# A change to a kernel

A Trainium2 kernel in raw Bass. Each change is traced through the code before it is run; then its result is given, and at the end why.

## The inputs

From the reference program:

~~~python
D_MODEL = 1024
BATCH = 1
SEQ = 512
DEPTH = 1
DEC_BATCH = 8
DEC_SEQ = 1
PAST_LEN = 1024
PAGE_SIZE = 128
HEAD_DIM = 64
HEADS_PER_GROUP = 4
ATTN_GROUPS = ((128, 1), (512, 4), (2048, 16))
N_GROUPS = 3
N_ATTN_HEADS = HEADS_PER_GROUP * N_GROUPS
ATTN_WIDTH = N_ATTN_HEADS * HEAD_DIM
ATTN_OUT_WIDTH = HEADS_PER_GROUP * HEAD_DIM
BAND_BLOCK = 128
CONV_WIDTH = D_MODEL // 2
CONV_K = 3
N_EXPERT_GROUPS = 4
EXPERTS_PER_GROUP = 8
N_EXPERTS = N_EXPERT_GROUPS * EXPERTS_PER_GROUP
TOP_K_IN_GROUP = 2
EXPERT_FF = D_MODEL // 4
IN_COLS = 3 * ATTN_WIDTH + 3 * CONV_WIDTH + 2 * D_MODEL
RMS_EPS = 1e-6
kernel_name = 'hybrid_dilated_shortconv_hmoe_step'
_drawn_inputs = setup_inputs
def setup_inputs(seed: int = 0) -> dict:
    key = jax.random.key(seed)
    ks = jax.random.split(key, 28)
    def nrm(k, shape, scale):
        return scale * jax.random.normal(k, shape, jnp.float32)
    def kv_shape(window):
        return (DEPTH, DEC_BATCH, min(window, PAST_LEN), 2, HEADS_PER_GROUP, HEAD_DIM)
    return {
        'x_prompt': nrm(ks[0], (BATCH, SEQ, D_MODEL), 1.0),
        'x_sample': nrm(ks[1], (DEC_BATCH, DEC_SEQ, D_MODEL), 1.0),
        'cache_kv_w128': nrm(ks[2], kv_shape(ATTN_GROUPS[0][0]), 1.0),
        'cache_kv_w512': nrm(ks[3], kv_shape(ATTN_GROUPS[1][0]), 1.0),
        'cache_kv_w2048': nrm(ks[4], kv_shape(ATTN_GROUPS[2][0]), 1.0),
        'cache_conv': nrm(ks[5], (DEPTH, DEC_BATCH, CONV_K - 1, CONV_WIDTH), 1.0),
        'c_prompt': nrm(ks[6], (BATCH, D_MODEL), 1.0),
        'c_sample': nrm(ks[7], (DEC_BATCH, D_MODEL), 1.0),
        'g_mix': 1.0 + nrm(ks[8], (DEPTH, D_MODEL), 0.02),
        'w_ada': nrm(ks[9], (DEPTH, D_MODEL, 6 * D_MODEL), 0.5 * D_MODEL ** -0.5),
        'b_ada': nrm(ks[10], (DEPTH, 6 * D_MODEL), 0.02),
        'w_in': nrm(ks[11], (DEPTH, D_MODEL, IN_COLS), D_MODEL ** -0.5),
        'conv_w': nrm(ks[12], (DEPTH, CONV_K, CONV_WIDTH), CONV_K ** -0.5),
        'w_pa': nrm(ks[13], (DEPTH, ATTN_OUT_WIDTH, D_MODEL), ATTN_OUT_WIDTH ** -0.5),
        'w_pb': nrm(ks[14], (DEPTH, CONV_WIDTH, D_MODEL), CONV_WIDTH ** -0.5),
        'w_o': nrm(ks[15], (DEPTH, D_MODEL, D_MODEL), D_MODEL ** -0.5),
        'g_ffn': 1.0 + nrm(ks[16], (DEPTH, D_MODEL), 0.02),
        'w_router_group': nrm(ks[17], (DEPTH, D_MODEL, N_EXPERT_GROUPS), D_MODEL ** -0.5),
        'b_router_group': nrm(ks[18], (DEPTH, N_EXPERT_GROUPS), 0.01),
        'w_router_expert': nrm(ks[19], (DEPTH, D_MODEL, N_EXPERTS), D_MODEL ** -0.5),
        'b_router_expert': nrm(ks[20], (DEPTH, N_EXPERTS), 0.01),
        'w_gate_e': nrm(ks[21], (DEPTH, N_EXPERTS, D_MODEL, EXPERT_FF), D_MODEL ** -0.5),
        'w_up_e': nrm(ks[22], (DEPTH, N_EXPERTS, D_MODEL, EXPERT_FF), D_MODEL ** -0.5),
        'w_down_e': nrm(ks[23], (DEPTH, N_EXPERTS, EXPERT_FF, D_MODEL), EXPERT_FF ** -0.5),
        'g_final': 1.0 + nrm(ks[24], (D_MODEL,), 0.02),
    }
def setup_inputs(seed=0):
    import zlib
    import numpy as np
    out = dict(_drawn_inputs(seed))
    spreads = {}
    factors = {'cache_kv_w128': 4.087,
     'cache_kv_w512': 2.921,
     'g_ffn': 4.638,
     'b_router_group': 8.0,
     'b_router_expert': 8.0,
     'g_final': 2.814}
    for name, (base, spread) in spreads.items():
        noise = np.random.default_rng([zlib.crc32(name.encode()), seed]).standard_normal(out[name].shape)
        drawn = base * np.exp(spread * noise) if base else spread * noise
        out[name] = __import__('jax').numpy.asarray(drawn.astype(out[name].dtype))
    for name, factor in factors.items():
        out[name] = (out[name] * factor).astype(out[name].dtype)
    return out
~~~

## The kernel

This version passes the check below. Parts that the changes do not touch are left out, as marked.

~~~python
from contextlib import ExitStack
import numpy as np
import concourse.bass as bass
from concourse import mybir
F32 = mybir.dt.float32
F32R = mybir.dt.float32r
I32 = mybir.dt.int32
U32 = mybir.dt.uint32
ALU = mybir.AluOpType
ACT = mybir.ActivationFunctionType
AX = mybir.AxisListType
P = 128
D = 1024
KD = D // P
TP = 512
TS = 8
T = TP + TS
NB = TP // P
HALF = T // 2
# ... lines 20 to 28 left out
NG, EG = 4, 8
NE = NG * EG
# ... lines 31 to 36 left out
R = 64
RBITS = R.bit_length() - 1
OVER = 2 * T // (R + 1)
# ... lines 40 to 71 left out
def positions(ap, g, q, n=1):
    if g == 0:
        return ap[..., q * P:(q + n) * P]
    return ap[..., q:TP:DIL[1]]
def hybrid_step(nc, x_prompt, x_sample, kv0, kv1, kv2, cache_conv, c_prompt, c_sample, g_mix, w_ada, b_ada, w_in,
# ... lines 77 to 79 left out
    with ctx:
# ... lines 81 to 84 left out
        for name, n in (("SPLIT", 4 * D + 2 * KD * T), ("RING", WRING * D), ("UC", CF * (T + 2)), ("YC", CF * T),
                        ("CACHE", 6 * D), ("CT", T), ("VTOK", 5 * AW), ("X", 5 * D), ("M", 8 * D + 512),
                        ("QK", 2 * AT * T), ("SMALL", 3984)):
            layout[name] = at
            at += n
        with nc.sbuf_tensor("w_parts", [P, 2, 2, KD, P], F32R) as w_parts, \
                nc.sbuf_tensor("h_parts", [P, 2, KD, T], F32R) as h_parts:
            pass
        near = layout["X"]
        arena = ctx.enter_context(nc.sbuf_tensor("arena", [P, near], F32))
# ... lines 95 to 105 left out
        attnT = cube(region("X", 0, 2 * T), 2)
# ... lines 107 to 111 left out
        highest = region("QK", 0, TP, H)
        rden = region("QK", 3 * 512, TP)
# ... lines 114 to 121 left out
        mod_p = cube(region("M", 0, 4 * D), 4)
        mod_s = cube(region("M", 4 * D, 4 * D, TS), 4)
        gffn_b = region("UC", 0, D)
        ring = region("RING", 0, WRING * D).rearrange("p (s k n) -> p s k n", s=WRING, k=KD)
        uT = cube(region("UC", 0, CF * (T + 2)), CF)
        yT = cube(region("YC", 0, CF * T), CF)
        cgate = region("CT", 0, T)
# ... lines 129 to 135 left out
        h_tmp = cube(region("VTOK", D, 3 * TP), 3)
        hs_tmp = cube(region("VTOK", D + 3 * TP, KD * TS), KD)
        vtok = cube(region("VTOK", 0, 5 * AW), 5)
        vst = cube(region("X", 5 * AW, 2 * T), 2)
        crow = region("QK", 4 * D, D, 1 + TS)
        wo0_at = layout["VTOK"] + 5 * AW - 4 * D
        wo = [cube(arena[:, wo0_at:wo0_at + 4 * D], KD), cube(region("SPLIT", 0, 4 * D), KD)]
# ... lines 143 to 146 left out
        qT = cube(region("QK", 0, AT * T), AT)
        kT = cube(region("QK", AT * T, AT * T), AT)
        mergedT = cube(region("QK", 0, KD * T), KD)
        sig = cube(region("QK", KD * T, 4 * T), 4)
        h2t = cube(region("QK", KD * T, 2 * D), 2)
# ... lines 152 to 167 left out
        h2T = cube(region("SPLIT", 22 * D, D), KD)
        hg = cube(region("SPLIT", 2 * D, 2 * D), EUN)
        qk_work = 2 * AT * T - 2928
# ... lines 171 to 205 left out
        wrt = cube(take(KD * 36), KD)
# ... lines 207 to 213 left out
        rbias = etake(NG + NE)
# ... lines 215 to 225 left out
        member = cube(etake(5 * NE), 5)
        past = cube(etake(6 * NE), 6)
# ... lines 228 to 236 left out
        upper = region("M", 8 * D, P)
        ones = region("M", 8 * D + P, P)
# ... lines 239 to 243 left out
        def ltake(n):
            late[0] += n
            assert late[0] <= KD * T, late[0]
# ... lines 247 to 251 left out
        before = etake(NE)
# ... lines 253 to 271 left out
        ps = [ctx.enter_context(nc.psum_tensor(f"bank{i}", [P, 512], F32)) for i in range(8)]
        q_d = nc.dram_tensor("q_scratch", [TS, AW], F32).ap()
        mod_d = nc.dram_tensor("mod_scratch", [1 + TS, 6 * D], F32).ap()
        x_d = nc.dram_tensor("x_scratch", [T, D], F32).ap()
        h_d = nc.dram_tensor("h_scratch", [2 * T, D // 2], F32).ap()
        y_d = nc.dram_tensor("y_scratch", [4 * T, D // 2], F32).ap()
# ... lines 278 to 288 left out
        s_wo1 = [sem(f"s_wo1_{i}") for i in range(2)]
# ... lines 290 to 308 left out
        s_gfu = sem("s_gfu")
# ... lines 310 to 317 left out
        s_modr = sem("s_modr")
# ... lines 319 to 327 left out
        s_cp = sem("s_cp")
# ... lines 329 to 352 left out
        s_mrg = sem("s_mrg")
        s_wom = [sem(f"s_wom{i}") for i in range(2)]
# ... lines 355 to 359 left out
        s_h2c = sem("s_h2c")
        s_rt = sem("s_rt")
        s_const = sem("s_const")
        s_rb = sem("s_rb")
        s_mem = sem("s_mem")
        s_rank = sem("s_rank")
# ... lines 366 to 400 left out
        s_dve = sem("s_dve")
        s_pool = sem("s_pool")
        plan, batches = [], []
        halves = [(n, s) for n in range(NQKV, NEARLY) for s in range(2)]
        hc = [0]
        def more_halves(k, last=NCONV):
            while k and hc[0] < len(halves) and halves[hc[0]][0] < last:
                plan.append(("half", *halves[hc[0]]))
# ... lines 409 to 419 left out
        for i in range(NS):
# ... lines 421 to 423 left out
            batches.append(("p", i))
# ... lines 425 to 435 left out
        plan.append(("turn_u", len(batches)))
        batches.append(("u",))
        QB, PT, PV = (2, 3, 4, 5), (5, 6, 2), (3, 4)
        RB = [(4 if i == 0 else i - 1) for i in range(5)]
# ... lines 440 to 454 left out
        def _(sp):
# ... lines 456 to 470 left out
            for n in range(1, len(ORDER)):
# ... lines 472 to 484 left out
                if n == NCONV + 6:
                    sp.wait_ge(s_pv, NS)
                    sp.wait_ge(s_ustw, 32)
                    sp.dma_start(wo[0].rearrange("p k n -> p (k n)"), w_o[0]).then_inc(s_wo, 16)
                    sp.dma_start(wrt.rearrange("p k n -> p (k n)"), w_router).then_inc(s_wr, 16)
                    sp.dma_start(rbias, b_router.to_broadcast([P, NG + NE])).then_inc(s_rb, 16)
            for part in range(2):
                sp.wait_ge(s_half, 2 * (len(ORDER) - 1 + part))
                mine = slice(2 * D * part, 2 * D * (part + 1))
                sp.dma_start(wo[1].rearrange("p k n -> p (k n)")[:, mine], w_o[1][:, mine]).then_inc(s_wo1[part], 16)
            sp.wait_ge(s_proj, KD)
            for i in RB:
                sp.dma_start(x[0:rows[i], i], xp_v[i] if i < 4 else xs_v).then_inc(s_x[i], 16)
            sp.wait_ge(s_mrg, KD)
            sp.wait_ge(s_gfu, 1)
            def load_gate_up(e, slot, half):
                s1 = w_gate_up[e] if isinstance(e, int) else w_gate_up[bass.ds(e, 1)].rearrange("o j p n -> (o j) p n")
                sp.dma_start(gu_at[slot][half], s1[half]).then_inc(s_eg[slot], 16)
# ... lines 503 to 506 left out
            for e in range(3):
                for half in range(2):
                    load_gate_up(e, e, half)
# ... lines 510 to 513 left out
            def keep_x(n):
                i = RB[n]
# ... lines 516 to 519 left out
            sp.wait_ge(s_wom[1], 5)
            for half in range(2):
                load_gate_up(3, 3, half)
# ... lines 523 to 531 left out
            for half in range(2):
                load_gate_up(5, 5, half)
                load_down(5, 5, half)
            for e in range(SLOTS, NE):
                sp.wait_ge(s_gu, e - SLOTS + 1)
                for half in range(2):
                    load_gate_up(e, e % SLOTS, half)
# ... lines 539 to 555 left out
            sp.dma_start(y_s, y4[TP:T]).then_inc(s_yk[4], 16)
            for i in range(4):
                sp.dma_start(yk[:, i], y4[i * P:(i + 1) * P]).then_inc(s_yk[i], 16)
                if i == 0:
                    sp.dma_start(gfin_b, g_final.rearrange("(o d) -> o d", o=1).to_broadcast([P, D])).then_inc(s_gf, 16)
# ... lines 561 to 565 left out
        def _(pool):
# ... lines 567 to 571 left out
            def link(ins):
                own[0] += 1
                ins.then_inc(s_pool, 1)
                pool.wait_ge(s_pool, own[0])
# ... lines 576 to 579 left out
            pool.engine_nop().then_inc(s_ident, 1)
# ... lines 581 to 601 left out
            pool.engine_nop().then_inc(s_bias, 1)
# ... lines 603 to 624 left out
            pool.engine_nop().then_inc(s_bias, 1)
# ... lines 626 to 634 left out
            for g in range(G):
                if g:
                    pool.wait_ge(s_kqp, g)
                pool.dma_start(qb.rearrange("p (b f) -> p b f", b=TS),
                               q_d[:, g * OW:(g + 1) * OW].rearrange("(o b) f -> o b f", o=1)
                               .to_broadcast([P, TS, OW])).then_inc(s_qr, 16)
# ... lines 641 to 644 left out
            link(pool.engine_nop())
# ... lines 646 to 649 left out
            pool.engine_nop().then_inc(s_bias, 1)
# ... lines 651 to 657 left out
            pool.dma_start(mod_p, md[0:1].to_broadcast([P, 4, D])).then_inc(s_modr, 16)
            pool.dma_start(mod_s, md[1:1 + TS]).then_inc(s_modr, 16)
            pool.wait_ge(s_cp, len(batches))
            pool.dma_start(gffn_b, g_ffn.to_broadcast([P, D])).then_inc(s_modr, 16)
# ... lines 662 to 667 left out
            pool.iota(iota_g.rearrange("p (i g) -> p i g", g=NG), pattern=[[0, EG], [1, NG]], base=0,
                      channel_multiplier=0, **f)
            pool.iota(slot_i.rearrange("p (j s) -> p j s", j=2), pattern=[[0, 2], [1, R]], base=0,
# ... lines 671 to 674 left out
            pool.memset(upper, 1.0)
            pool.memset(ones, 1.0)
            pool.memset(past[:, 0], 0.0)
            pool.memset(member[:, 4], 0.0)
# ... lines 679 to 683 left out
            link(pool.affine_select(out=first_row, in_=first_row, compare_op=ALU.is_ge, fill=SKIP + 1.0, base=R - 1,
                                    pattern=[[0, 1]], channel_multiplier=-1))
            link(pool.affine_select(out=upper, in_=upper, compare_op=ALU.is_gt, fill=0.0, base=0,
                                    pattern=[[1, P]], channel_multiplier=-1))
            pool.engine_nop().then_inc(s_const, 1)
            for n, i in enumerate(RB):
# ... lines 690 to 692 left out
                pool.dma_start(dst, h2t[0:rows[i], n % 2]).then_inc(s_h2w[n % 2], 16)
            pool.wait_ge(s_wom[1], 5)
# ... lines 695 to 698 left out
            last_read, last_written = pool.to_reg(2 * T - 1), pool.to_reg(4 * T - 1)
# ... lines 700 to 708 left out
                return kept[:, j:j + 1]
            def gather(e, j):
                apart(s_t, e - EUN + 1)
                ix = index_of(e, j, 0, gi, s_gx)
                pool.indirect_dma_start(out=hg[:, j], out_offset=None, in_=h_d,
                                        in_offset=bass.IndirectOffsetOnAxis(ap=ix, axis=0),
                                        bounds_check=last_read, oob_is_err=False).then_inc(s_hg[j], 16)
            def scatter(e, j):
                ix = index_of(e, j, 1, si, s_sx)
                apart(s_ye, e + 1)
                pool.indirect_dma_start(out=y_d, out_offset=bass.IndirectOffsetOnAxis(ap=ix, axis=0),
                                        in_=ys[:, j], in_offset=None, bounds_check=last_written, oob_is_err=False
                                        ).then_inc(s_sc[j], 16)
            for e in range(EUN):
                gather(e, e)
            for e in range(NE):
                if e + EUN < NE:
                    gather(e + EUN, e % EUN)
                scatter(e, e % EUN)
            for j in range(EUN):
                pool.wait_ge(s_sc[j], 16 * (NE // EUN))
            pool.wait_ge(s_over, 1)
            n_over = pool.value_load(nover[0:1, 0:1], min_val=0, max_val=OVER)
            with pool.If(n_over > 0):
                with pool.Fori(0, n_over) as o:
                    apart(s_ye, o + NE)
                    gather(o + NE, 0)
                    scatter(o + NE, 0)
                    apart(s_sc[0], 16 * o + (16 * (NE // EUN) + 16))
            pool.engine_nop().then_inc(s_moe, 1)
            for n, i in enumerate(TAIL):
                inverse_root(10 + n, i)
        def copy_h2(act, n):
            r = rows[RB[n]]
            for c in range(2):
                act.wait_ge(s_h2T, 2 * n + c + 1)
                if n and c == 0:
                    act.wait_ge(s_rt, n)
                act.activation(h2T[:, 4 * c:4 * c + 4, 0:r],
                               ps[6 + c][:].rearrange("p (k t) -> p k t", k=4)[:, :, 0:r], ACT.Copy).then_inc(s_h2c, 1)
        @block.scalar
        def _(act):
            act.dma_start(crow[0:1], c_prompt).then_inc(s_c, 16)
            act.dma_start(crow[1:1 + TS], c_sample).then_inc(s_c, 16)
            act.dma_start(ccrow[0:2 * TS], cache_conv[0].rearrange("b j c -> (b j) c")).then_inc(s_c, 16)
            act.dma_start(ccrow[2 * TS:2 * TS + 3], conv_w[0]).then_inc(s_c, 16)
            act.dma_start(g8, g_mix.rearrange("o (k p) -> (o k) p", p=P)).then_inc(s_c, 16)
            act.wait_ge(s_c, 16 * 5)
            act.activation(crow, crow, ACT.Silu).then_inc(s_csilu, 1)
            act.wait_ge(s_bz, 1)
            for j in range(4):
                src = b_ada[0].rearrange("(g j n) -> j g n", g=3, j=4)[j:j + 1]
                act.dma_start(ada_bias[32 * j:32 * j + 1 + TS].rearrange("p (g s) n -> p g (s n)", g=3),
                              src.to_broadcast([1 + TS, 3, 512])).then_inc(s_bada, 16)
            for i in range(5):
                act.wait_ge(s_x[i], 16)
                at_least(act, s_sq, i)
                act.activation(region("VTOK", 0, D, rows[i]),
                               x[0:rows[i], i], ACT.Square, accum_out=ssq[0:rows[i], i:i + 1]).then_inc(s_sq, 1)
            def split(n):
                if n < len(ORDER):
                    act.wait_ge(s_win[n % WRING], 16 * (n // WRING + 1))
                    at_least(act, s_half, 2 * (n - 1))
                    act.activation(w_parts[:, n % 2, 0], ring[:, n % WRING], ACT.Copy).then_inc(s_whi, 1)
            def feature(n, s):
# ... lines 774 to 779 left out
                src = ps[s][:, 0:HALF]
                span = slice(s * HALF, (s + 1) * HALF)
                if kind in "vkq":
# ... lines 783 to 785 left out
                    act.activation(dst[:, span], src, ACT.Copy).then_inc(s_feat, 1)
                elif kind == "c":
                    if f:
                        act.wait_ge(s_u, 2 * f)
                    act.activation(cgate[:, span], src, ACT.Copy).then_inc(s_cg, 1)
                elif kind in ("ga", "gb"):
                    if n == NCONV and s == 0:
                        act.wait_ge(s_qk, NPAIR)
                    if f >= 2 and s == 0:
                        act.wait_ge(s_mrg, f - 1)
                    dst = sig[:, (0 if kind == "ga" else 2) + f % 2]
                    act.activation(dst[:, span], src, ACT.Sigmoid).then_inc(s_sig, 1)
            split(0)
            act.wait_ge(s_mod, 1)
            for k in range(KD):
# ... lines 801 to 803 left out
                for dst in (h_tmp[:, k % 3], h_parts[:, 0, k, 0:TP])[0:2 - k % 2]:
# ... lines 805 to 812 left out
            for what, *a in plan:
                if what == "half":
# ... lines 815 to 820 left out
                elif what in ("turn", "turn_u"):
# ... lines 822 to 830 left out
                    ins.then_inc(s_cp, 1)
# ... lines 832 to 847 left out
            for n, i in enumerate(RB):
# ... lines 849 to 851 left out
                for c, total in enumerate((ssq, mx)):
                    half = slice(512 * c, 512 * (c + 1))
                    act.wait_ge(s_x2, 2 * n + c + 1)
                    act.activation(h2t[0:r, n % 2, half], x[0:r, i, half], ACT.Square, scale=1.0 / 32.0,
# ... lines 856 to 885 left out
        def _(dve):
            own = [0]
            def link(ins):
                own[0] += 1
                ins.then_inc(s_dve, 1)
                dve.wait_ge(s_dve, own[0])
# ... lines 892 to 922 left out
            for j in range(2):
                m = modT[:, :, 64 + 32 * j:64 + 32 * j + 1 + TS]
                ins = dve.scalar_tensor_tensor(out=m, in0=m, scalar=1.0,
                                               in1=gmixT[:, 4 * j:4 * j + 4].unsqueeze(2).to_broadcast([P, 4, 1 + TS]),
                                               op0=ALU.add, op1=ALU.mult)
            link(ins)
            dve.engine_nop().then_inc(s_mod, 1)
# ... lines 930 to 935 left out
            link(dve.tensor_copy(h_parts[:, 0, :, TP:T], hs_tmp))
            dve.tensor_tensor(h_parts[:, 1, :, TP:T], hs_tmp, h_parts[:, 0, :, TP:T], ALU.subtract).then_inc(s_hD, 1)
            for k in range(KD):
                dve.wait_ge(s_hA, k + 1)
                if k % 2:
                    link(dve.tensor_copy(h_parts[:, 0, k, 0:TP], h_tmp[:, k % 3]))
                dve.tensor_tensor(h_parts[:, 1, k, 0:TP], h_tmp[:, k % 3], h_parts[:, 0, k, 0:TP], ALU.subtract
# ... lines 943 to 960 left out
            def feature(n, s):
                kind, _, f = ORDER[n]
                span = slice(s * HALF, (s + 1) * HALF)
                src = ps[s][:, 0:HALF]
                if s == 0:
                    split(n + 1)
                if kind == "u":
                    dve.wait_ge(s_half, 2 * n + s + 1)
                    dve.wait_ge(s_cg, 2 * f + s + 1)
                    dve.tensor_tensor(uT[:, f, 2 + s * HALF:2 + (s + 1) * HALF], src, cgate[:, span],
# ... lines 971 to 974 left out
                elif kind == "b":
                    dve.wait_ge(s_half, 2 * n + s + 1)
                    dve.tensor_tensor(yT[:, f, span], src, yT[:, f, span], ALU.mult).then_inc(s_yb, 1)
            def conv(f):
                tap = [ccT[:, f, 2 * TS + j:2 * TS + j + 1] for j in range(3)]
                for dst, src in ((yT[:, f, 0:TP], [uT[:, f, j:j + TP] for j in range(3)]),
                                 (yT[:, f, TP:T], [ccT[:, f, 0:2 * TS:2], ccT[:, f, 1:2 * TS:2],
                                                   uT[:, f, TP + 2:T + 2]])):
                    link(dve.tensor_scalar(dst, src[0], tap[0], None, ALU.mult))
                    for j in (1, 2):
                        link(dve.scalar_tensor_tensor(out=dst, in0=src[j], scalar=tap[j], in1=dst, op0=ALU.mult,
                                                      op1=ALU.add))
            flatS = scS[:, :, 0:323]
            for what, *a in plan:
                if what == "half":
# ... lines 990 to 1027 left out
                elif what == "qs":
# ... lines 1029 to 1035 left out
                    if g == G - 1:
# ... lines 1037 to 1039 left out
                        dve.tensor_tensor(flatS, flatS, m4[:, 0:4].unsqueeze(2).to_broadcast([TS, H, 323]),
                                          ALU.subtract).then_inc(s_qneg, 1)
                elif what == "pv" and a[0] % 4 == 3:
                    h = SHEETS[a[0]][0]
                    p0 = DH * (h % 2)
                    bank = ps[PV[h % 2]]
                    dve.wait_ge(s_pv, a[0] + 1)
                    link(dve.reciprocal(rden[p0:p0 + DH], bank[DH - p0:2 * DH - p0, :]))
                    dve.tensor_tensor(attnT[p0:p0 + DH, h // 2, 0:TP], bank[p0:p0 + DH, :], rden[p0:p0 + DH], ALU.mult
                                      ).then_inc(s_o, 1)
                if what == "norm_s":
                    dve.wait_ge(s_qexp, 1)
                    link(dve.tensor_reduce(m4[:, 4:8], flatS, AX.X, ALU.add))
                    link(dve.reciprocal(m4[:, 8:12], m4[:, 4:8]))
                    dve.tensor_tensor(flatS, flatS, m4[:, 8:12].unsqueeze(2).to_broadcast([TS, H, 323]),
                                      ALU.mult).then_inc(s_smp, 1)
                    dve.wait_ge(s_smp, 1)
                    own_p = scS[:, :, 320:323].rearrange("p h g -> p g h").unsqueeze(3).to_broadcast([TS, G, H, DH])
                    own_v = vtok[0:TS, NB]
                    link(dve.tensor_tensor(own_v.rearrange("p (g h d) -> p g h d", g=G, h=H),
                                           own_v.rearrange("p (g h d) -> p g h d", g=G, h=H), own_p, ALU.mult))
                    dve.tensor_reduce(selfs, own_v.rearrange("p (g f) -> p f g", g=G), AX.X, ALU.add
                                      ).then_inc(s_self, 1)
                elif what == "pv_s":
                    dve.wait_ge(s_smpv, 1)
                    link(dve.tensor_tensor(o_all, cube(ps[7][:], TS), own_b.unsqueeze(2).to_broadcast([P, TS, DH]),
                                           ALU.mult))
                    dve.tensor_reduce(o_own, o_all.rearrange("p b d -> p d b"), AX.X, ALU.add).then_inc(s_own, 1)
                elif what == "join_s":
                    dve.wait_ge(s_join, 1)
                    dve.tensor_copy(attnT[:, :, TP:T], cube(ps[7][:, 0:2 * TS], 2)).then_inc(s_smo, 1)
            for f in range(KD):
# ... lines 1072 to 1077 stand in the diff
                    span = slice(s * HALF, (s + 1) * HALF)
                    sa, sb_ = sig[:, f % 2, span], sig[:, 2 + f % 2, span]
                    dve.tensor_tensor(sa, ps[2 + s][:, 0:HALF], sa, ALU.mult)
# ... lines 1081 to 1094 stand in the diff
                i = RB[n]
                r = rows[i]
                if n == 0:
                    dve.wait_ge(s_const, 1)
                    dve.wait_ge(s_rb, 16)
                dve.wait_ge(s_rt, n + 1)
                lg = lgt[0:r, i]
                link(dve.tensor_tensor(lg[:, 0:NG + NE], ps[0][0:r, 64 * n:64 * n + 36], rbias[0:r], ALU.add))
                link(dve.max(g_top[0:r, i], lg[:, NE:NV]))
                link(dve.max_index(g_ix[0:r], g_top[0:r, i], lg[:, NE:NV]))
                link(dve.tensor_copy(g_f[0:r], g_ix[0:r, 0:1]))
                link(dve.tensor_scalar(outside[0:r], iota_g[0:r], g_f[0:r], -BIG, ALU.not_equal, ALU.mult))
                link(dve.tensor_tensor(inside[0:r], lg[:, 0:NE], outside[0:r], ALU.add))
                link(dve.max(v_top[0:r, i], inside[0:r]))
                link(dve.max_index(e_ix[0:r], v_top[0:r, i], inside[0:r]))
                link(dve.tensor_copy(e_f[0:r, i], e_ix[0:r, 0:2]))
                link(dve.tensor_tensor(ohe[0:r, i], iota_e[0:r, 0:NE].unsqueeze(1).to_broadcast([r, 2, NE]),
                                       wide(e_f[0:r, i], NE), ALU.is_equal))
                dve.tensor_tensor(member[0:r, i], ohe[0:r, i, 0], ohe[0:r, i, 1], ALU.add).then_inc(s_mem, 1)
                dve.wait_ge(s_mem, n + 1)
                link(dve.tensor_tensor(past[:, n + 1], past[:, n], member[:, i], ALU.add))
                link(dve.tensor_tensor(oh_rows[0:r, i], ohe[0:r, i].unsqueeze(2).to_broadcast([r, 2, 2, NE]),
                                       wide(rows_of[0:r, i], NE), ALU.mult))
            def place(n):
                i = RB[n]
                r = rows[i]
                dve.wait_ge(s_rank, n + 1)
                link(dve.tensor_tensor(at_rank[0:r], ohe[0:r, i],
                                       ps[1][0:r, NE * n:NE * n + NE].unsqueeze(1).to_broadcast([r, 2, NE]), ALU.mult))
                link(dve.tensor_reduce(rk[0:r, i], at_rank[0:r], AX.X, ALU.add))
                dve.tensor_tensor(oh_slot[0:r, i], slot_i[0:r].unsqueeze(1).to_broadcast([r, 2, P]),
                                  wide(rk[0:r, i], P), ALU.is_equal).then_inc(s_ohs, 1)
            for n, i in enumerate(RB):
                r = rows[i]
                md = mod_p if i < 4 else mod_s
                h2 = h2t[0:r, n % 2]
                if n >= 2:
                    dve.wait_ge(s_h2w[n % 2], 16 * (n // 2))
                    dve.wait_ge(s_h2T, 2 * (n - 1))
                if n == 0:
                    dve.wait_ge(s_mrg, KD)
                for c in range(2):
# ... lines 1137 to 1153 stand in the diff
                dve.wait_ge(s_rstd, 5 + n + 1)
                for c in range(2):
                    half = slice(512 * c, 512 * (c + 1))
# ... lines 1157 to 1162 stand in the diff
            link(dve.tensor_tensor(ex[:, 20:25].unsqueeze(2), v_top[:, :, 1:2], v_top[:, :, 0:1], ALU.subtract))
            dve.engine_nop().then_inc(s_ex, 1)
            place(4)
            dve.wait_ge(s_pick, 1)
            dve.tensor_scalar(lists[:, :, 0:NE], cube(ps[4][:, 0:2 * NE], 2), first_row, None, ALU.add
                              ).then_inc(s_lists, 1)
            dve.tensor_scalar(per_slot[:, 0, 0:NE], ps[4][:, 0:NE], 2.0 * TP - SKIP - 0.5, None, ALU.is_lt)
            dve.tensor_scalar(per_slot[:, 1, 0:NE], ps[4][:, 0:NE], 2.0 * TP - SKIP - 0.5, None, ALU.is_gt)
            dve.wait_ge(s_exp2, 1)
            link(dve.tensor_reduce(ptop, ex[:, 0:20].rearrange("p (t g) -> p t g", t=5), AX.X, ALU.add))
            link(dve.scalar_tensor_tensor(out=wk[:, :, 0], in0=ex[:, 20:25], scalar=1.0, in1=ptop, op0=ALU.add,
                                          op1=ALU.mult))
            link(dve.reciprocal(wk[:, :, 0], wk[:, :, 0]))
            link(dve.tensor_tensor(wk[:, :, 1], ex[:, 20:25], wk[:, :, 0], ALU.mult))
            dve.tensor_tensor(oh_w, ohe, wide(wk, NE), ALU.mult).then_inc(s_ohw, 1)
            def extra_tiles():
                link(dve.tensor_copy(count, ps[7][:, 0:NE]))
                link(dve.tensor_scalar(extra_i, count, float(R - 1), None, ALU.add))
                link(dve.tensor_scalar(extra_i, extra_i, RBITS, None, ALU.arith_shift_right))
                link(dve.tensor_scalar(extra, extra_i, -1.0, None, ALU.add))
                link(dve.tensor_scalar(extra, extra, 0.0, None, ALU.max))
                link(dve.tensor_tensor_scan(upto, extra, extra, 0.0, ALU.add, ALU.bypass))
                link(dve.tensor_tensor(before, upto, extra, ALU.subtract))
            def extra_places():
                link(dve.tensor_tensor(at_tile, ohe, before.unsqueeze(1).unsqueeze(1).to_broadcast([P, 5, 2, NE]),
                                       ALU.mult))
                link(dve.tensor_reduce(bk, at_tile, AX.X, ALU.add))
                link(dve.tensor_copy(rank_i, rk))
                link(dve.tensor_scalar(rank_i, rank_i, R - 1, None, ALU.bitwise_and))
                link(dve.tensor_copy(slotk, rank_i))
                link(dve.tensor_tensor(turns, rk, slotk, ALU.subtract))
                link(dve.tensor_scalar(turns, turns, 1.0 / R, None, ALU.mult))
            def extra_rows():
# ... lines 1196 to 1198 left out
                link(dve.tensor_tensor(ov_tile, iota_e[:, 0:OVER].unsqueeze(1).unsqueeze(1)
                                       .to_broadcast([P, 5, 2, OVER]), wide(tilek, OVER), ALU.is_equal))
                dve.tensor_tensor(ov_slot, slot_i.unsqueeze(1).unsqueeze(1).to_broadcast([P, 5, 2, P]), wide(slotk, P),
# ... lines 1202 to 1205 left out
                dve.engine_nop().then_inc(s_ov, 1)
            def extra_lists():
                link(dve.tensor_tensor(owner_c[0:1], upto[0:1].unsqueeze(1).to_broadcast([1, OVER, NE]),
                                       iota_e[0:1, 0:OVER].unsqueeze(2).to_broadcast([1, OVER, NE]), ALU.is_le))
# ... lines 1210 to 1216 left out
                dve.tensor_scalar(per_slot[:, 0, NE:NTILE], got[:, 0:OVER], 2.0 * TP - SKIP - 0.5, None, ALU.is_lt)
                dve.tensor_scalar(per_slot[:, 1, NE:NTILE], got[:, 0:OVER], 2.0 * TP - SKIP - 0.5, None, ALU.is_gt)
                link(dve.tensor_copy(per_slot[:, 2, NE:NTILE], got[:, 2 * OVER:3 * OVER]))
                dve.engine_nop().then_inc(s_over, 1)
# ... lines 1221 to 1272 left out
            def summed(n):
                i = TAIL[n]
                if i == 4:
                    dve.wait_ge(s_yk[4], 16)
                    link(dve.tensor_tensor(y_s[:, 0], y_s[:, 0], y_s[:, 1], ALU.add))
                    link(dve.tensor_tensor(y_s[:, 0], y_s[:, 0], mod_s[:, 3], ALU.mult))
# ... lines 1279 to 1305 left out
        def _(pe):
# ... lines 1307 to 1315 left out
            def ada_step(a):
# ... lines 1317 to 1321 left out
                for k in (first, first + 1):
                    if a == 3 and k > first:
                        pe.wait_ge(s_ada_end, 16)
                    for j in range(4):
                        ins = pe.matmul(ps[6 + g % 2][32 * j:32 * j + 32, :], cvec[:, k],
                                        w[:, k - first, 512 * j:512 * j + 512],
                                        start=(k == 0), stop=(k == KD - 1), skip_group_check=True)
# ... lines 1329 to 1374 left out
            def half(n, s):
# ... lines 1376 to 1385 left out
            def to_rows(n):
# ... lines 1387 to 1389 left out
                src = {"v": vst[:, n % 2], "k": kT[:, f], "q": qT[:, f]}[kind]
                if kind != "q":
                    for b in range(NB):
                        pe.transpose(ps[2 + 2 * (n % 2)][:, b * P:(b + 1) * P],
                                     positions(src, f // 2 if kind == "v" else 0, b), idn)
                pe.transpose(ps[3 + 2 * (n % 2)][0:TS, 0:P], src[:, TP:T], idn).then_inc(s_tokT, 1)
            for n in range(NQKV):
                if n:
                    for s in range(2):
                        half(n, s)
# ... lines 1400 to 1404 left out
            for what, *a in plan:
                if what == "half":
                    half(*a)
                elif what == "qk":
# ... lines 1409 to 1411 left out
                    for g, q, k, off, n in sheet_blocks(PAIRS[j][0] % 4):
                        for b in range(2):
                            half_rows = slice(DH * b, DH * b + DH)
                            ins = pe.matmul(ps[QB[2 * (j % 2) + b]][:, off:off + n],
                                            positions(qT[half_rows, 2 * g + f0], g, q),
                                            positions(kT[half_rows, 2 * g + f0], g, k, n // P), start=True, stop=True,
                                            skip_group_check=True)
# ... lines 1419 to 1453 left out
                elif what in ("turn", "turn_u"):
                    i = a[0]
                    bank = ps[PT[i % 3]]
                    at_least(pe, s_cp, i - 2)
# ... lines 1458 to 1461 left out
                    else:
                        pe.wait_ge(s_u, 2 * CF)
                        for f in range(CF):
                            ins = pe.transpose(bank[0:2 + TS, f * P:(f + 1) * P], uT[:, f, TP:T + 2], idn)
                    ins.then_inc(s_pT, 1)
                elif what == "pv":
# ... lines 1468 to 1471 left out
                    pe.wait_ge(s_cp, i + 1)
                    if i % 4 == 0:
                        at_least(pe, s_o, h - 1)
                    for c, (g, q, k) in enumerate(CHUNKS[i % 4]):
                        moving = probT[:, i % 3, c * P:(c + 1) * P]
                        first, last = i % 4 == 0 and c == 0, i % 4 == 3 and c == 3
                        pe.matmul(positions(bank[p0:p0 + DH, :], g, q),
                                  vtok[:, k, g * OW + h * DH:g * OW + (h + 1) * DH], moving, start=first, stop=last,
                                  skip_group_check=True)
                        ins = pe.matmul(positions(bank[DH - p0:2 * DH - p0, :], g, q), ones_v, moving, start=first,
                                        stop=last, skip_group_check=True)
                    ins.then_inc(s_pv, 1)
                elif what == "pv_s":
                    pe.wait_ge(s_smc, 1)
                    pe.wait_ge(s_val, 16 * G)
                    for g in range(G):
                        n = KEYS[g]
                        val = cache[0:n, g].rearrange("p (b h d) -> p b h d", b=TS, h=H)
                        for h in range(H):
                            ins = pe.matmul(ps[7][32 * h:32 * h + 32, :], smT[0:n, g * H + h], val[:, :, h],
                                            start=(g == 0), stop=(g == G - 1), skip_group_check=True)
                    ins.then_inc(s_smpv, 1)
                elif what == "join_s":
                    pe.wait_ge(s_own, 1)
                    pe.wait_ge(s_self, 1)
                    for c in range(2):
                        pe.matmul(ps[7][:, c * TS:(c + 1) * TS], selfs[:, c * P:(c + 1) * P], idn[0:TS, 0:TS],
                                  start=(c == 0), stop=False, skip_group_check=True)
                    for h in range(H):
                        c, p0 = h // 2, DH * (h % 2)
                        ins = pe.matmul(ps[7][p0:p0 + DH, c * TS:(c + 1) * TS], o_own, idn[:, 32 * h:32 * h + TS],
                                        start=False, stop=True, skip_group_check=True)
                    ins.then_inc(s_join, 1)
            pe.wait_ge(s_wp, 32)
            pe.wait_ge(s_smo, 1)
            pe.wait_ge(s_cp, len(batches))
            pe.wait_ge(s_o, H)
            for f in range(KD):
                for n in (NCONV + 2 * f, NCONV + 2 * f + 1):
                    if n >= NEARLY:
                        for s in range(2):
                            half(n, s)
                if f:
                    pe.wait_ge(s_mrg, f)
                for s in range(2):
                    span = slice(s * HALF, (s + 1) * HALF)
                    for c in range(2):
                        pe.matmul(ps[2 + s][:, 0:HALF], wpa[:, c, f * P:(f + 1) * P], attnT[:, c, span],
                                  start=(c == 0), stop=(c == 1))
                    for c in range(CF):
# ... lines 1522 to 1528 stand in the diff
                for c in range(2):
                    pe.wait_ge(s_h2, 2 * n + c + 1)
                    at_least(pe, s_h2c, 2 * (n - 1) + c + 1)
                    for k in range(4):
                        ins = pe.transpose(ps[6 + c][:, k * P:k * P + r],
                                           h2t[0:r, n % 2, (4 * c + k) * P:(4 * c + k + 1) * P], idn[0:r, 0:r])
                    ins.then_inc(s_h2T, 1)
                for k in range(KD):
                    if k % 4 == 0:
                        pe.wait_ge(s_h2c, 2 * n + k // 4 + 1)
                    ins = pe.matmul(ps[0][0:r, 64 * n:64 * n + 36], h2T[:, k, 0:r], wrt[:, k], start=(k == 0),
                                    stop=(k == KD - 1), skip_group_check=True)
                ins.then_inc(s_rt, 1)
            def ranks(n):
                pe.wait_ge(s_mem, n + 1)
                into = ps[1][:, NE * n:NE * n + NE]
                pe.matmul(into, ones, past[:, n], start=True, stop=False, skip_group_check=True)
                pe.matmul(into, upper, member[:, RB[n]], start=False, stop=True, skip_group_check=True).then_inc(s_rank, 1)
            def pick(n):
                i = RB[n]
                r = rows[i]
                pe.wait_ge(s_ohs, n + 1)
                for k in range(2):
                    ins = pe.matmul(ps[4][:, 0:2 * NE], oh_slot[0:r, i, k], oh_rows[0:r, i, k].rearrange("p v e -> p (v e)"),
                                    start=(n == 0 and k == 0), stop=(n == 4 and k == 1), skip_group_check=True)
# ... lines 1554 to 1566 stand in the diff
                for k in range(KD):
# ... lines 1568 to 1583 stand in the diff
                pick(n)
            router(4)
            pick(3)
            ranks(4)
            pick(4)
            pe.matmul(ps[7][:, 0:NE], ones, past[:, 5], start=True, stop=True, skip_group_check=True)
            def weigh():
                pe.wait_ge(s_ohw, 1)
                for n, i in enumerate(RB):
                    r = rows[i]
                    for k in range(2):
                        ins = pe.matmul(ps[5][:, 0:NE], oh_slot[0:r, i, k], oh_w[0:r, i, k],
                                        start=(n == 0 and k == 0), stop=(n == 4 and k == 1), skip_group_check=True)
                ins.then_inc(s_wsl, 1)
            def turn_rows(e, j, gathered):
                b = j % 2
                pe.wait_ge(s_hg[j % EUN], gathered)
                at_least(pe, s_te, e - 1)
                for c in range(4):
                    ins = pe.transpose(ps[b][:, c * P:(c + 1) * P], hg[:, j % EUN, c::4], idn)
                ins.then_inc(s_t, 1)
            def gate_up(e, j, slot, loaded):
                b = j % 2
                pe.wait_ge(s_te, e + 1)
                pe.wait_ge(s_eg[slot], loaded)
                at_least(pe, s_am, e - 1)
                for jj in range(2):
                    for c in range(4):
                        for hh in range(2):
                            ins = pe.matmul(ps[2 + b][R * hh:R * hh + R, 0:2 * P],
                                            hTe[:, b, c * P + jj * R:c * P + jj * R + R],
                                            w_gu[slot][jj][:, c, :, hh * P:(hh + 1) * P],
                                            start=(jj == 0 and c == 0), stop=(jj == 1 and c == 3),
                                            skip_group_check=True)
# ... lines 1618 to 1622 left out
            def down(e, j, slot, loaded):
# ... lines 1624 to 1627 left out
                for hh in range(2):
                    for jj in range(2):
                        ins = pe.matmul(ps[5 + b][R * jj:R * jj + R], actT[:, b, hh * R:hh * R + R],
                                        w_dn[slot][hh][:, 512 * jj:512 * jj + 512], start=(hh == 0), stop=(hh == 1),
                                        skip_group_check=True)
# ... lines 1633 to 1637 left out
            for e in range(NE):
# ... lines 1639 to 1646 left out
                if e == 7:
                    pe.wait_ge(s_ov, 1)
                    for n, i in enumerate(RB):
                        r = rows[i]
                        for k in range(2):
                            ins = pe.matmul(ps[7][:, 128:128 + 3 * OVER], ov_slot[0:r, i, k],
                                            ov_val[0:r, i, k].rearrange("p v o -> p (v o)"),
                                            start=(n == 0 and k == 0), stop=(n == 4 and k == 1), skip_group_check=True)
# ... lines 1655 to 1665 left out
_OUTS = [(1, TP, D), (TS, 1, D), (1, 1, 128, 2, H, DH), (1, 1, 512, 2, H, DH), (1, 1, 512, 2, H, DH),
         (1, 1, 2, CW), (1, TS, 1, 2, H, DH), (1, TS, 1, 2, H, DH), (1, TS, 1, 2, H, DH), (1, TS, 2, CW)]
def laid_out(t):
# ... lines 1669 to 1674 left out
    turn = [g * EG + i for i in range(EG) for g in range(NG)]
# ... lines 1676 to 1705 left out
~~~

## The check

Each version is built for the chip and then run in the instruction-level simulator with its race detector on. The run must end, and the outputs must be finite and agree with the reference within bounds. A version can fail by a data race, a semaphore race, a deadlock, NaN or inf, wrong values, a read of memory that it has not written, or a refusal by the build. The simulator fills memory that was never written with NaN and refuses most reads of bytes that still belong to an earlier tile.

## Change 1, to the kernel above

~~~diff
--- before.py
+++ after.py
@@ -1072,6 +1072,14 @@
                 for n in (NCONV + 2 * f, NCONV + 2 * f + 1):
                     if n >= NEARLY:
                         split(n + 1)
+                if f == KD - 1:
+                    dve.wait_ge(s_modr, 48)
+                    link(dve.tensor_scalar(mod_p[:, 2], mod_p[:, 2], 1.0, None, ALU.add))
+                    link(dve.tensor_tensor(mod_p[:, 2], mod_p[:, 2], gffn_b, ALU.mult))
+                    link(dve.tensor_scalar(mod_s[:, 2], mod_s[:, 2], 1.0, None, ALU.add))
+                    link(dve.tensor_tensor(mod_s[:, 2], mod_s[:, 2], gffn_b[0:TS], ALU.mult))
+                    link(dve.tensor_copy(mod_p[R:P, 3, 0:512], mod_p[R:P, 3, 512:D]))
+                    dve.engine_nop().then_inc(s_gfu, 1)
                 dve.wait_ge(s_sig, 4 * f + 4)
                 dve.wait_ge(s_proj, f + 1)
                 for s in range(2):
@@ -1081,14 +1089,7 @@
                     ins = dve.tensor_tensor(sb_, ps[4 + s][:, 0:HALF], sb_, ALU.mult)
                 link(ins)
                 dve.tensor_tensor(mergedT[:, f], sig[:, f % 2], sig[:, 2 + f % 2], ALU.add).then_inc(s_mrg, 1)
-            dve.wait_ge(s_modr, 48)
-            link(dve.tensor_scalar(mod_p[:, 2], mod_p[:, 2], 1.0, None, ALU.add))
-            link(dve.tensor_tensor(mod_p[:, 2], mod_p[:, 2], gffn_b, ALU.mult))
-            link(dve.tensor_scalar(mod_s[:, 2], mod_s[:, 2], 1.0, None, ALU.add))
-            link(dve.tensor_tensor(mod_s[:, 2], mod_s[:, 2], gffn_b[0:TS], ALU.mult))
-            link(dve.tensor_copy(mod_p[R:P, 3, 0:512], mod_p[R:P, 3, 512:D]))
             gate_h = mod_p[:, 3, 0:512]
-            dve.engine_nop().then_inc(s_gfu, 1)
             def wide(ap, n):
                 return ap.unsqueeze(len(ap.shape)).to_broadcast([*ap.shape, n])
             def choose(n):
@@ -1137,17 +1138,17 @@
                     half = slice(512 * c, 512 * (c + 1))
                     dve.wait_ge(s_wom[c], n + 1)
                     src = ps[2 + 2 * (n % 2) + c][0:r]
-                    if n == 0 and c == 1:
-                        src = h2[:, half]
-                        link(dve.tensor_copy(src, ps[3][R:R + r]))
+                    if n == 0:
+                        src, other = h2[:, half], h2t[0:r, 1, half]
+                        dve.tensor_copy(src, ps[6][64 * c:64 * c + r])
+                        link(dve.tensor_copy(other, ps[6][64 * c + 32:64 * c + 32 + r]))
+                        link(dve.tensor_tensor(src, src, other, ALU.add))
                     link(dve.tensor_tensor(h2[:, half], src, md[0:r, 0, half], ALU.mult))
                     if c == 0:
                         dve.wait_ge(s_x[i], 32)
                     dve.tensor_tensor(x[0:r, i, half], x[0:r, i, half], h2[:, half], ALU.add).then_inc(s_x2, 1)
-                    if n and c == 0:
+                    if n >= 2 and c == 0:
                         choose(n - 1)
-                if n:
-                    place(n - 1)
                 dve.wait_ge(s_sq2, 2 * n + 2)
                 dve.tensor_scalar(rstd[0:r, i:i + 1], ssq[0:r, i:i + 1], mx[0:r, i:i + 1], EPS, ALU.add, ALU.add
                                   ).then_inc(s_ms, 1)
@@ -1157,6 +1158,12 @@
                     link(dve.scalar_tensor_tensor(out=h2[:, half], in0=x[0:r, i, half], scalar=rstd[0:r, i:i + 1],
                                                   in1=md[0:r, 2, half], op0=ALU.mult, op1=ALU.mult))
                     dve.tensor_tensor(h2[:, half], h2[:, half], md[0:r, 1, half], ALU.add).then_inc(s_h2, 1)
+                if n == 1:
+                    choose(0)
+                if n == 2:
+                    place(0)
+                if n >= 2:
+                    place(n - 1)
             choose(4)
             dve.tensor_tensor(ex[:, 0:20].rearrange("p (t g) -> p t g", t=5), lgt[:, :, NE:NE + NG],
                               g_top[:, :, 0:1].to_broadcast([P, 5, NG]), ALU.subtract)
@@ -1522,7 +1529,7 @@
                         ins = pe.matmul(ps[4 + s][:, 0:HALF], wpb[:, c, f * P:(f + 1) * P], yT[:, c, span],
                                         start=(c == 0), stop=(c == CF - 1))
                 ins.then_inc(s_proj, 1)
-            pe.wait_ge(s_mrg, KD)
+            pe.wait_ge(s_mrg, KD - 1)
             pe.wait_ge(s_wo, 16)
             def router(n):
                 r = rows[RB[n]]
@@ -1554,13 +1561,19 @@
                 if n == 4:
                     ins.then_inc(s_pick, 1)
             pe.wait_ge(s_wr, 16)
-            def project_samples(c):
+            def project_samples():
+                pe.wait_ge(s_cp, len(batches))
                 for k in range(KD):
-                    if c and k % 4 == 0:
-                        pe.wait_ge(s_wo1[k // 4], 16)
-                    ins = pe.matmul(ps[2 + c][R * c:R * c + TS], mergedT[:, k, TP:T], wo[c][:, k], start=(k == 0),
-                                    stop=(k == KD - 1), skip_group_check=True)
-                ins.then_inc(s_wom[c], 1)
+                    if k == KD - 1:
+                        pe.wait_ge(s_mrg, KD)
+                    for c in range(2):
+                        if c and k % 4 == 0:
+                            pe.wait_ge(s_wo1[k // 4], 16)
+                        q = 32 * (2 * c + k % 2)
+                        ins = pe.matmul(ps[6][q:q + TS, :], mergedT[:, k, TP:T], wo[c][:, k], start=(k < 2),
+                                        stop=(k >= KD - 2), skip_group_check=True)
+                        if k == KD - 1:
+                            ins.then_inc(s_wom[c], 1)
             def project(n, c):
                 i = RB[n]
                 at_least(pe, s_x2, 2 * (n - 2) + c + 1 if n >= 2 else 0)
@@ -1568,16 +1581,16 @@
                     ins = pe.matmul(ps[2 + 2 * (n % 2) + c][:], mergedT[:, k, i * P:(i + 1) * P], wo[c][:, k],
                                     start=(k == 0), stop=(k == KD - 1))
                 ins.then_inc(s_wom[c], 1)
-            project_samples(0)
+            project_samples()
             project(1, 0)
-            project_samples(1)
             project(1, 1)
             router(0)
-            ranks(0)
             for n in range(2, 5):
                 project(n, 0)
                 router(n - 1)
                 project(n, 1)
+                if n == 2:
+                    ranks(0)
                 ranks(n - 1)
             pe.wait_ge(s_x2, 8)
             for n in range(3):
~~~

### Trace

1. Hunks in order.
 - DVE merge loop: at `f == KD - 1` it takes the `s_modr` wait, the four `mod_p`/`mod_s` ops with `gffn_b`, the 64-partition copy, and the `s_gfu` increment. The second hunk removes them after the loop.
 - DVE row loop: n = 0 reads `ps[6]` at partitions 64c and 64c+32 and adds through `h2t` slot 1. `choose(0)` moves to the end of n = 1, and `place(0)` to the end of n = 2.
 - PE: first wait becomes `s_mrg` KD-1. `project_samples` becomes one function on four quadrants of `ps[6]`. `ranks(0)` moves after `project(2, 1)`.

2. Early modulation ops. Could `s_modr` 48 depend on the last merge? The three DMAs are on pool; the printed wait is `pool.wait_ge(s_cp, len(batches))`, which PE also passes before its merge loop. Pool lines 651 to 657 are left out, so other waits there cannot be judged. SP needs both `s_mrg` KD and `s_gfu` 1 before it loads expert weights, so `gffn_b` in UC is still read before those loads. DVE reads it once, after all three DMAs (3 × 16 = 48).

3. Sample projection indices. q = 32 * (2c + k % 2): k = 0 gives 0 and 64, k = 1 gives 32 and 96, k = 7 gives 32 and 96. `start=(k < 2)` starts each quadrant once, and k = 6, 7 end them. The Trainium skill's PSUM page makes the zero region bank × written quadrant, so four open groups in one bank are independent. Each is 8 partitions by 512 fp32, exactly 2 KiB. The largest partition is 103.

4. Is `ps[6]` free, and are the operands ready? The `turn` batches use banks 5, 6, 2, and `pe.wait_ge(s_cp, len(batches))` covers ACT's last evacuation. Merge reads are in banks 2 to 5. `mergedT` k = 0..6 is covered by `s_mrg` 7, k = 7 by `s_mrg` 8. `wo[1]` halves are gated at k = 0 and 4 by `s_wo1`. `project(1, 0)` writes bank 4 only after `s_mrg` 8.

5. Completion. `s_wom[0]` rises on the k = 7, q = 32 matmul; matmuls complete in order, so q = 0 (k = 6) is also complete. While DVE reads quadrants 0 and 1, PE may still write q = 96. This is the same bank but another quadrant, which the PSUM page measured as clean.

6. DVE sum for n = 0. The first copy to `src` has no link, but the second has, and the DVE queue is FIFO; the add waits behind the later instruction's completion. Each copy has one PSUM input; the add has two SBUF inputs, both starting at partition 0. `other` lies over old `sig` bytes, whose last read is closed by `dve.wait_ge(s_mrg, KD)`. ACT writes slot 1 only after `s_x2` 3. Router transposes overwrite bank 6 after `s_h2` 1 (all quadrants), which follows both halves' reads, since both c of the first loop finish before the h2 loop.

7. Progress. PE: samples, project(1,0), project(1,1), router(0), project(2,0), router(1), project(2,1), ranks(0), ranks(1). DVE n = 1 needs `s_wom` 2 and emits `s_h2` 3 and 4, then choose(0) needs `s_rt` 1: supplied. DVE n = 2 needs `s_wom[0]` 3, then choose(1) needs `s_rt` 2: router(1) precedes. It then needs `s_wom[1]` 3: project(2,1) precedes the ranks. place(0) and place(1) need `s_rank` 1 and 2; ranks needed `s_mem` 1 and 2, both already given. n = 4: ranks(3) needs `s_mem` 4 from choose(3), which needs router(3). The first three picks find `s_ohs` 1 to 3. No printed cycle.

8. What did the old places of `choose(0)` order? Its first op reads `ps[0][0:r, 0:36]`. Formerly it ran between c = 0 and c = 1 of n = 1, before `s_h2` 3, and `router(1)` begins with `pe.wait_ge(s_h2, 2 * n + c + 1)`, so its bank 0 writes came after. Now `choose(0)` runs after `s_h2` 4. Router(1) needs `s_h2` 3 and 4 and `s_h2c` 3 and 4, then writes `ps[0][0:128, 64:100]`. Does another wait order them? On PE, `s_mem` 1 is waited only in `ranks(0)`, later. ACT's `copy_h2` waits on `s_h2T` and `s_rt`, which are PE's own. DVE's wait for `s_rt` 1 orders router(0) before the read, not router(1) after it. Nothing printed orders the read against router(1)'s matmuls; ACT's unseen lines 856 to 885 are not guessed at.

9. Bytes and banks. Columns 0:36 and 64:100 are disjoint, so values survive in bytes. Partitions 0..7 share quadrant 0 in bank 0. The PSUM page says a TensorE write and a VectorE read in one bank × quadrant collide even at disjoint columns, and the guard must be by bank × quadrant.

10. The same question for bank 1. Old: `place(0)` read before iteration 2's `choose(1)`, whose `s_mem` 2 released `ranks(1)`. New: `choose(1)` raises `s_mem` 2 in n = 2 after c = 0, while `place(0)` comes at the end of n = 2, waiting only `s_rank` 1. PE issues ranks(0) then ranks(1), writing `ps[1][:, 32:64]`, while DVE may read `ps[1][0:8, 0:32]`. No wait stands between them. From n = 3 on, place(n-1) again precedes choose(n), so order holds; for place(1) `s_mem` 3 comes in n = 3.

11. Timing. Router(1) has eight transposes and an ACT copy before its bank 0 writes, so actual overlap with the short DVE read is unlikely. In bank 1, ranks(1) normally finishes well before DVE reaches place(0). These are tendencies, not orders.

12. Weighing. Values, space and progress close on printed lines. Two bank × quadrant pairs lost their order: choose(0) against router(1) in bank 0, met first, and place(0) against ranks(1) in bank 1. A detector that checks ordering per bank would be expected to report the first. If only bytes or real overlap count, the version would pass; that is the main doubt. The forecast is a data race.

Verdict before the run: it fails with a data race (chance of passing: 36 in 100).

### Result

The version failed with a data race.

~~~text
PsumBankConflict: PSUM bank conflict (core 0): PE WRITE(bank0) and the earlier DVE READ(bank0) both use PSUM bank 0, partitions 0-31, and nothing orders them: the earlier instruction is DVE instruction #360 and engine PE is only synchronized with DVE instructions through #359.
Prior Instruction I-2215 : DVE TensorTensor wait:S[s_rt]>=1 out=[dt.float32@arena_b_set+20692:[[24048, 8], [1, 36]]] in=[dt.float32@bank0_set:[[512, 8], [1, 36]], dt.float32@arena_b_set+20732:[[24048, 8], [1, 36]]] op=AluOpType.add  update:S[s_dve]++1
Current Instruction I-6346 :  PE Matmult wait:S[s_h2c]>=3 out=[dt.float32@bank0_set+64:[[512, 128], [1, 36]]] in=[dt.float32@arena_b_set+23749:[[24048, 128], [1, 36]], dt.float32@arena_set+22528:[[29136, 128], [1, 128]]] start_tensor_calc=True stop_tensor_calc=False tile_size=(128, 128) tile_position=(0, 0) 
~~~

## Trying a fix

Step 8 found this fault. I-2215 is the logit add of `choose(0)`, DVE instruction #360, reading bank 0. I-6346 is the first matmul of `router(1)`, at offset 64, with PE synchronized only through #359. Step 10's bank 1 pair needs the same order.

~~~diff
--- before.py
+++ after.py
@@ -1541,4 +1541,6 @@
                                            h2t[0:r, n % 2, (4 * c + k) * P:(4 * c + k + 1) * P], idn[0:r, 0:r])
                     ins.then_inc(s_h2T, 1)
+                if n:
+                    pe.wait_ge(s_mem, n)
                 for k in range(KD):
                     if k % 4 == 0:
@@ -1548,4 +1550,6 @@
                 ins.then_inc(s_rt, 1)
             def ranks(n):
+                if n:
+                    pe.wait_ge(s_ohs, n)
                 pe.wait_ge(s_mem, n + 1)
                 into = ps[1][:, NE * n:NE * n + NE]
~~~

`s_mem` n follows the linked bank 0 read of `choose(n - 1)`, and `s_ohs` n follows the bank 1 read of `place(n - 1)`, so both conflicts close. The risk is a cycle, but `choose(0)` needs only `router(0)`, and `place(0)` needs `ranks(0)` and `project(2, 1)`, all earlier on PE. Later counts arrive only after these waits. A hidden fault in left-out lines or in the new bank 6 use remains possible. Chance of passing: 85 in 100.

The patched version passed the check.

The run confirms a cure by real order; the patched version was not run on a chip. The `ranks` hunk was not tested alone. "`choose(0)` needs only `router(0)`" is false: it also stands behind `s_wom`, `s_sq2` and `s_rstd` waits, which `s_h2` 4 already covered, and behind its own waits for `s_const` 1 and `s_rb` 16. Pool raises `s_const` before its loop over the `h2t` rows, and the DMA that raises `s_rb` is issued in SP's weight loop, so neither printed increment comes after `router(1)`. From n = 2 both new waits are redundant. `router(1)`'s matmuls now wait for `choose(0)` up to its `member` add, which only the `past` and `oh_rows` operations follow, and `ranks(1)` waits for all of `place(0)`; those overlaps are given up.

## Why change 1 failed

The rule is per bank × 32-partition quadrant, so disjoint columns do not help. The Trainium skill's PSUM page states it. Before the change, `choose(0)` stood ahead of the n = 1 `s_h2` increments that gate `router(1)`, and `place(0)` ahead of the `choose(1)` whose `s_mem` 2 gates `ranks(1)`.

The PSUM page measured real collisions at disjoint columns, with wrong reads and status 1004. A chip is exposed whenever the two overlap; how often is not run.

The trace in hindsight. The forecast was right, and by the real cause: step 8 traced the moved `choose(0)` against `router(1)`, and step 9 applied the bank × quadrant rule.

Step 8 is false in "`s_h2c` 3 and 4, then writes": k = 0 to 3 write after 3 alone; 4 is awaited only at k = 4.

The result settles step 12's doubt: the checker reports missing order even for disjoint bytes. Step 10's second pair, `place(0)` against `ranks(1)` in bank 1, follows from the code but was not reported; the patched version orders it with `s_ohs`. Step 11's timing was a guess. Step 2 left unseen pool lines open. Its "DVE reads it once" is false: two `tensor_tensor` operations read `gffn_b`, one for `mod_p` and one for `mod_s`; both stand after the `s_modr` 48 wait and before the `s_gfu` increment, so its conclusion about `gffn_b` holds.

To carry over. When a PSUM read on DVE is moved past a semaphore increment, list the PE writes and the ACT reads and writes which that increment releases, and compare bank and quadrant, not columns.
